# A change to a kernel

A Trainium2 kernel in raw Bass. Each change is traced through the code before it is run; then its result is given, and at the end why.

## The inputs

From the reference program:

~~~python
D_MODEL = 1024
BATCH = 1
SEQ = 1024
DEPTH = 1
N_META = 16
HG_HEADS = 8
HG_DK = 128
HG_DV = D_MODEL // HG_HEADS
HG_KWIDTH = HG_HEADS * HG_DK
HG_VWIDTH = HG_HEADS * HG_DV
CHUNK = 64
SUB = 16
POOL_WINDOWS = (2, 4, 8, 16)
POOL_GROUPS = len(POOL_WINDOWS)
POOL_WIDTH = D_MODEL
POOL_GDIM = POOL_WIDTH // POOL_GROUPS
EPS = 1e-6
IN_SIZES = (HG_KWIDTH, HG_KWIDTH, HG_VWIDTH, HG_VWIDTH, POOL_WIDTH, POOL_WIDTH, D_MODEL, D_MODEL)
IN_COLS = sum(IN_SIZES)
kernel_name = 'hybrid_hgrn2_pool_block'
_drawn_inputs = setup_inputs
def setup_inputs(seed: int = 0) -> dict:
    key = jax.random.key(seed)
    ks = jax.random.split(key, 13)
    nrm = jax.random.normal
    d = D_MODEL
    f32 = jnp.float32
    return {
        'x': nrm(ks[0], (BATCH, SEQ, d), f32),
        'meta_tokens': nrm(ks[1], (N_META, d), f32),
        'norm_w': 1.0 + 0.02 * nrm(ks[2], (DEPTH, d), f32),
        'w_in': nrm(ks[3], (DEPTH, d, IN_COLS), f32) * d ** -0.5,
        'b_in': 0.01 * nrm(ks[4], (DEPTH, IN_COLS), f32),
        'lb_logits': 0.1 * nrm(ks[5], (DEPTH + 1, HG_KWIDTH), f32),
        'hg_norm_w': 1.0 + 0.02 * nrm(ks[6], (DEPTH, HG_VWIDTH), f32),
        'pool_w': nrm(ks[7], (DEPTH, POOL_GROUPS, POOL_GDIM, POOL_GDIM), f32) * POOL_GDIM ** -0.5,
        'pool_scale': 1.0 + 0.02 * nrm(ks[8], (DEPTH, POOL_WIDTH), f32),
        'w_down_hg': nrm(ks[9], (DEPTH, HG_VWIDTH, d), f32) * HG_VWIDTH ** -0.5,
        'w_down_pool': nrm(ks[10], (DEPTH, POOL_WIDTH, d), f32) * POOL_WIDTH ** -0.5,
        'w_out': nrm(ks[11], (DEPTH, d, d), f32) * d ** -0.5,
        'final_norm_w': 1.0 + 0.02 * nrm(ks[12], (d,), f32),
    }
def setup_inputs(seed=0):
    import zlib
    import numpy as np
    out = dict(_drawn_inputs(seed))
    spreads = {}
    factors = {'meta_tokens': 4.583,
     'norm_w': 3.662,
     'b_in': 6.119,
     'hg_norm_w': 8.0,
     'pool_scale': 8.0,
     'final_norm_w': 2.89}
    for name, (base, spread) in spreads.items():
        noise = np.random.default_rng([zlib.crc32(name.encode()), seed]).standard_normal(out[name].shape)
        drawn = base * np.exp(spread * noise) if base else spread * noise
        out[name] = jnp.asarray(drawn.astype(out[name].dtype))
    for name, factor in factors.items():
        out[name] = (out[name] * factor).astype(out[name].dtype)
    return out
~~~

## The kernel

This version passes the check below. Parts that the changes do not touch are left out, as marked.

~~~python
from contextlib import ExitStack
import concourse.bass as bass
from concourse import mybir
ALU = mybir.AluOpType
ACT = mybir.ActivationFunctionType
AX = mybir.AxisListType
F32 = mybir.dt.float32
F32R = mybir.dt.float32r
U8 = mybir.dt.uint8
ds = bass.ds
P = 128
D = 1024
NK = D // P
SEQ = 1024
META = 16
L = META + SEQ
HEADS = 8
CHUNKS = SEQ // P
LEVELS = 7
HALF = 512
WINDOWS = (2, 4, 8, 16)
EPS = 1e-6
Q, F, V, G, U, PG, MH, MP = range(8)
WITH_META = ((0, 348), (348, 346), (694, 346))
# ... lines 25 to 30 stand in the diff
def stream_order():
    order = []
    for j in range(HEADS):
        order += [("in", 8 * F + j), ("in", 8 * V + j), ("in", 8 * Q + j)]
        if j:
# ... lines 36 to 49 left out
def first_unit(j):
    return 0 if isinstance(j, int) and j == 0 else j * 10 - 2
def first_block(j):
    return 0 if isinstance(j, int) and j == 0 else j * 4 - 1
class Steps:
    def __init__(self, eng, sem):
        self.eng, self.sem, self.base, self.n = eng, sem, 0, 0
    def mark(self, instruction):
        instruction.then_inc(self.sem, 1)
        self.n += 1
    def settle(self):
        self.eng.wait_ge(self.sem, self.base + self.n)
    def enter(self, i, i0, per):
        self.start = self.base + self.n
        self.base, self.n = (i - i0) * per + self.start, 0
    def leave(self, per, times):
        assert self.n == per, (self.n, per)
        self.base, self.n = self.start + per * times, 0
def hybrid_block(nc, x, meta, norm_w, wstream, pool_w, b_in, lb_logits, hg_norm_w, pool_scale, final_norm_w, out):
    names = ExitStack()
# ... lines 70 to 76 stand in the diff
            "state_done", "o_mm", "o_squared", "o_mean", "o_rstd", "o_normed", "o_tr", "a_done", "gate_done",
            "smp_stored0", "smp_stored1", "part_made", "part_stored0", "part_stored1",
            "pooled_done", "pgate_done", "pw_loaded", "pw_hi_done", "pw_lo_done", "c_done",
            "spill_loaded0", "spill_loaded1", "merged_done",
            "fnw_loaded", "xr_loaded0", "xr_loaded1", "z_done", "z_squared", "z_mean", "z_rstd",
            "row_done", "row_stored0", "row_stored1", "vec_step", "act_step",
        ]
        S = {n: names.enter_context(nc.semaphore(n)) for n in sem_names}
        here = [16512]
        def at(name, shape, dtype, offset=None):
            size = 4 if dtype != U8 else 1
            for n in shape[1:]:
                size *= n
            if offset is None:
                offset = here[0]
                here[0] += (size + 31) // 32 * 32
            return nc.alloc_sbuf_tensor_at(name, shape, dtype, offset=offset), offset
        h_hi, _ = at("h_hi", [P, NK, L], F32R)
        h_lo, _ = at("h_lo", [P, NK, L], F32R)
        a_hi, a_hi_at = at("a_hi", [P, NK, SEQ], F32R)
        a_lo, a_lo_at = at("a_lo", [P, NK, SEQ], F32R)
        raw, _ = at("raw", [P, 2, D], F32)
        w_hi, _ = at("w_hi", [P, 2, D], F32R)
        w_lo, _ = at("w_lo", [P, 2, D], F32R)
        bias, _ = at("bias", [P, 8, 8], F32)
        cur, _ = at("cur", [P, 3, 8], F32)
        lb, _ = at("lb", [P, HEADS], F32)
        one_minus_lb, _ = at("one_minus_lb", [P, HEADS], F32)
        hgw, _ = at("hgw", [P, HEADS], F32)
        psc, _ = at("psc", [P, NK], F32)
        logits, _ = at("logits", [P, 2, HEADS], F32)
        lexp, _ = at("lexp", [P, 2, HEADS], F32)
        lmax, _ = at("lmax", [P, HEADS], F32)
        x_ss, _ = at("x_ss", [P, 16], F32)
        x_ms, _ = at("x_ms", [P, 16], F32)
        x_rs, _ = at("x_rs", [P, 16], F32)
        o_ss, _ = at("o_ss", [P, CHUNKS], F32)
        o_ms, _ = at("o_ms", [P, CHUNKS], F32)
        o_rs, _ = at("o_rs", [P, CHUNKS], F32)
        minus_half, _ = at("minus_half", [P, 16], F32)
        ones, _ = at("ones", [P, 8], F32)
        ident, _ = at("ident", [P, P], F32)
        top = here[0]
        fg, _ = at("fg", [P, L], F32)
        sn, _ = at("sn", [P, L], F32)
        qr, _ = at("qr", [P, SEQ], F32)
        vt, _ = at("vt", [P, L], F32)
        gt, _ = at("gt", [P, SEQ], F32)
        gs, _ = at("gs", [P, HALF], F32)
        qt, _ = at("qt", [P, SEQ], F32)
        kt, _ = at("kt", [P, L], F32)
        tree, _ = at("tree", [P, L], F32)
        vv, _ = at("vv", [P, SEQ], F32)
        vm, _ = at("vm", [META, P], F32)
# ... lines 131 to 138 stand in the diff
        last = 4 * (NK - 1) * SEQ
        att, _ = at("att", [P, SEQ], F32, a_hi_at + last)
        ek, _ = at("ek", [P, SEQ], F32, a_lo_at + last)
        xin, _ = at("xin", [P, 3, D], F32, a_hi_at)
        nw, _ = at("nw", [P, D], F32, a_hi_at + 12288)
        hrow, _ = at("hrow", [P, 2, D], F32, a_hi_at + 16384)
        xsq, _ = at("xsq", [P, D], F32, a_hi_at + 24576)
        here[0] = top
        sm, _ = at("sm", [P, 2, HALF], F32)
        yb, _ = at("yb", [P, 2, HALF], F32)
        part, _ = at("part", [P, 2, HALF], F32)
        here[0] = top
        uu, _ = at("uu", [P, 2, L], F32)
        pool_a, _ = at("pool_a", [P, L], F32)
        pool_b, _ = at("pool_b", [P, L], F32)
        p_hi, _ = at("p_hi", [P, 2, SEQ], F32R)
        p_lo, _ = at("p_lo", [P, 2, SEQ], F32R)
        pg, _ = at("pg", [P, 2, SEQ], F32)
        pgs, _ = at("pgs", [P, HALF], F32)
        mx, _ = at("mx", [P, 2, HALF], F32)
        pw, _ = at("pw", [P, 512], F32)
        pw_hi, _ = at("pw_hi", [P, 512], F32R)
        pw_lo, _ = at("pw_lo", [P, 512], F32R)
# ... lines 162 to 164 left out
        sp_in, _ = at("sp_in", [P, 2, HALF], F32)
        pt_in, _ = at("pt_in", [P, 2, HALF], F32)
        mg, _ = at("mg", [P, 2, HALF], F32)
        wo0_hi, _ = at("wo0_hi", [P, NK, HALF], F32R)
        wo0_lo, _ = at("wo0_lo", [P, NK, HALF], F32R)
        assert here[0] <= 229368, here[0]
        zz, _ = at("zz", [P, CHUNKS, HALF], F32, a_hi_at + 16384)
        z1, _ = at("z1", [P, 2, HALF], F32, a_lo_at + 16384)
        xr, _ = at("xr", [P, 2, HALF], F32, a_lo_at + 20480)
        ob, _ = at("ob", [P, 2, HALF], F32, a_lo_at + 24576)
        fnw, _ = at("fnw", [P, D], F32, a_lo_at + 28672)
        row, _ = at("row", [P, 2, D], F32, yp_at)
        z_ss, _ = at("z_ss", [P, 2, CHUNKS], F32, yp_at + 8192)
        z_ms, _ = at("z_ms", [P, CHUNKS], F32, yp_at + 8320)
        z_rs, _ = at("z_rs", [P, CHUNKS], F32, yp_at + 8352)
        zsq, _ = at("zsq", [P, HALF], F32, yp_at + 8448)
        wo1_hi = a_hi[:, :, :].rearrange("p k t -> p (k t)")[:, 0:NK * HALF].rearrange("p (k n) -> p k n", k=NK)
        wo1_lo = a_lo[:, :, :].rearrange("p k t -> p (k t)")[:, 0:NK * HALF].rearrange("p (k n) -> p k n", k=NK)
        acc = [names.enter_context(nc.psum_tensor(f"acc{n}", [P, HALF], F32)) for n in range(4)]
        lev = names.enter_context(nc.psum_tensor("lev", [P, HALF], F32))
        misc = [names.enter_context(nc.psum_tensor(f"misc{n}", [P, HALF], F32)) for n in range(2)]
# ... lines 186 to 199 left out
        def level_view(t, m, h):
            return t.rearrange("p (b h j) -> p b h j", h=2, j=1 << m)[:, :, h, :]
# ... lines 202 to 210 left out
        def _(sp):
            sp.dma_start(xin[0:META, 0, :], meta[:, :]).then_inc(x_loaded[0], 16)
# ... lines 213 to 216 left out
            for i in range(3, CHUNKS + 1):
                sp.wait_ge(S["h_row"], i - 2)
# ... lines 219 to 229 left out
        def _(pool):
            steps = Steps(pool, S["pool_step"])
            steps.mark(pool.memset(ident[:, :], 0.0))
            steps.mark(pool.memset(minus_half[:, :], -0.5))
            steps.mark(pool.memset(ones[:, :], 1.0))
# ... lines 235 to 260 stand in the diff
            with pool.Fori(0, HEADS - 1) as r:
                o_rstd(r)
            def store_smp(n, u):
                for h in range(2):
                    pool.wait_ge(S["acc_read"], u + h + 1)
# ... lines 266 to 271 left out
            with pool.Fori(0, NK) as n:
                for h in range(2):
                    pool.wait_ge(S["part_made"], n * 2 + (h + 1))
                    pool.dma_start(part_dram[n, h], part[:, h, :]).then_inc(part_stored[h], 16)
            for h in range(2):
                pool.wait_ge(part_stored[h], 16 * NK)
                pool.wait_ge(smp_stored[h], 16 * NK)
# ... lines 279 to 282 left out
            pool.wait_ge(S["c_done"], 16)
# ... lines 284 to 288 left out
            with pool.Fori(1, NK) as n:
                for h in range(2):
                    pool.wait_ge(S["merged_done"], n * 2 + (h - 1))
                    load_spills(n, h)
            pool.wait_ge(S["acc_done"], U_OUT)
            pool.dma_start(fnw[:, :], final_norm_w[0:1, :].to_broadcast([P, D])).then_inc(S["fnw_loaded"], 16)
# ... lines 295 to 312 left out
        def _(act):
# ... lines 314 to 316 left out
            for dst, src in params:
                act.dma_start(dst, src).then_inc(S["params_loaded"], 16)
            act.dma_start(nw[:, :], norm_w[0:1, :].to_broadcast([P, D])).then_inc(S["norm_row_loaded"], 16)
            def split_hi(b, slot, free, dst=None, left=None):
                if left is not None:
                    act.wait_ge(S["acc_read"], left)
                act.wait_ge(raw_loaded[slot], b * 8 + (16 - 8 * slot))
                after(act, S["acc_done"], free)
                src = raw[:, slot, :] if dst is None else raw[:, slot, :].rearrange("p (k n) -> p k n", k=2)
                act.activation(w_hi[:, slot, :] if dst is None else dst, src, ACT.Copy).then_inc(S["w_hi_ready"], 1)
            def square_x(i):
                rows = tile_of(i)[0]
# ... lines 329 to 331 left out
                act.activation(xsq[0:rows, :], xin[0:rows, i % 3, :], ACT.Square,
                               accum_out=x_ss[0:rows, i:i + 1]).then_inc(S["x_squared"], 1)
            def h_high(i):
                rows, col = tile_of(i)
                act.wait_ge(S["h_tr"], i + 1)
                for q in range(2):
# ... lines 338 to 345 stand in the diff
            h_high(0)
            square_x(2)
            h_high(1)
# ... lines 349 to 356 stand in the diff
                    one = ds(m, 1) if not isinstance(m, int) else slice(m, m + 1)
                    steps.mark(act.activation(cur[:, row:row + 1, :], bias[:, one, :], ACT.Copy, scale=scale))
                copied(0, n, 1.0)
                if negate:
                    copied(1, n, -1.0)
                if before is not None:
                    copied(2, before, 1.0)
                steps.settle()
            def leave(u, bank, dst, n, func, part=None, row=0):
# ... lines 366 to 380 stand in the diff
            def leave_g(r, u, k):
                after(act, S["a_done"], r * 2)
                after(act, S["gate_done"], r * 2 + k)
                leave(u + 8 + k, BANKS10[8 + k], gt[:, k * HALF:(k + 1) * HALF], HALF, ACT.Identity, G, 2)
                act.activation(gs[:, :], acc[BANKS10[8 + k]][:, :], ACT.Sigmoid, bias=cur[:, 2, G:G + 1]) \
                    .then_inc(S["acc_read"], 1)
            def leave_gm(n, u, banks):
                act.wait_ge(S["acc_read"], u)
                biases(n, HEADS - 1)
                for h in range(2):
                    after(act, smp_stored[h], 16 * n)
                    leave(u + h, banks[h], gm[:, h, :], HALF, ACT.Sigmoid, MP) \
                        .then_inc(S["acc_read"], 1)
            def copy_v(r):
# ... lines 395 to 397 left out
                act.activation(vm[:, :], small[0:META, VM], ACT.Copy).then_inc(S["v_copied"], 1)
            def copy_k(r):
                act.wait_ge(S["k_tr"], r + 1)
                for q in range(2):
                    act.activation(ek[:, q * HALF:(q + 1) * HALF], misc[q][:, :], ACT.Copy)
                act.activation(km[:, :], small[0:META, KM], ACT.Copy).then_inc(S["k_copied"], 1)
            def square_o(r):
                act.wait_ge(S["o_mm"], r + 1)
                for q in range(2):
                    ins = act.activation(ek[:, q * HALF:(q + 1) * HALF], misc[q][:, :], ACT.Square)
# ... lines 408 to 420 stand in the diff
                split_hi(b + 1, 0, u, left=u)
# ... lines 422 to 431 stand in the diff
                leave_q(u, 1, BANKS10)
                split_hi(b + 4, 1, u + 8)
                leave_g(r, u, 0)
                square_o(r)
# ... lines 436 to 457 left out
            def mix_body(n, free):
# ... lines 459 to 461 left out
                for h in range(2):
                    after(act, S["part_made"], free + h)
                    leave(u + h, h, sm[:, h, :], HALF, ACT.Sigmoid, MH).then_inc(S["acc_read"], 1)
                split_hi(b + 2, 0, u + 2)
                for h in range(2):
                    leave(u + 2 + h, 2 + h, yb[:, h, :], HALF, ACT.Copy).then_inc(S["acc_read"], 1)
# ... lines 468 to 472 left out
            for h in range(2):
                act.wait_ge(part_stored[h], 16 * NK)
                act.wait_ge(smp_stored[h], 16 * NK)
            def pool_body(g):
# ... lines 477 to 480 left out
                for k in range(3):
                    c0, n = WITH_META[k]
                    leave(u + k, BANKS14[k], uu[:, 0, c0:c0 + n], n, ACT.Identity, U) \
                        .then_inc(S["acc_read"], 1)
                split_hi(b + 2, 0, u + 3)
                for k in range(3):
                    c0, n = WITH_META[k]
                    leave(u + 3 + k, BANKS14[3 + k], uu[:, 1, c0:c0 + n], n, ACT.Identity, U, 2) \
                        .then_inc(S["acc_read"], 1)
                split_hi(b + 3, 1, u + 6)
                act.wait_ge(S["pw_loaded"], g * 16 + 16)
                act.activation(pw_hi[:, :], pw[:, :], ACT.Copy).then_inc(S["pw_hi_done"], 1)
                after(act, S["c_done"], g * 4)
                for k in range(4):
# ... lines 495 to 500 left out
                    act.activation(pgs[:, :], acc[BANKS14[6 + k]][:, :], ACT.Sigmoid, bias=cur[:, row, PG:PG + 1]) \
                        .then_inc(S["acc_read"], 1)
                for k in range(4):
                    after(act, S["c_done"], g * 4 + (k - 1))
                    leave(u + 10 + k, BANKS14[10 + k], mx[:, k % 2, :], HALF, ACT.Copy).then_inc(S["acc_read"], 1)
# ... lines 506 to 510 left out
            act.wait_ge(S["c_done"], 16)
            def down_block(n, bank, split):
                split()
                for h in range(2):
                    after(act, S["merged_done"], n * 2 + (h - 1))
                    leave(n * 2 + (U_DOWN + h), bank + h, yp[:, h, :], HALF, ACT.Copy).then_inc(S["acc_read"], 1)
            down_block(0, 0, lambda: split_hi(BLK_DOWN + 1, 1, U_DOWN))
            down_block(1, 2, lambda: split_hi(BLK_DOWN + 2, 0, U_DOWN + 2))
            with act.Fori(1, NK // 2 - 1) as i:
# ... lines 520 to 530 stand in the diff
                if v:
                    act.wait_ge(S["z_squared"], v)
                src = zz[:, t, :] if n == 0 else z1[:, t % 2, :]
                act.activation(zsq[:, :], src, ACT.Square, accum_out=z_ss[:, n, t:t + 1]).then_inc(S["z_squared"], 1)
            for q in range(4):
                split_hi(BLK_OUT + 4 + q, q % 2, U_OUT, wo1_hi[:, 2 * q:2 * q + 2, :])
            act.wait_ge(S["merged_done"], 2 * NK)
            for v in range(2 * CHUNKS):
                after(act, S["z_done"], v - 1)
                leave(U_OUT + v, v % 4, ob[:, v % 2, :], HALF, ACT.Copy).then_inc(S["acc_read"], 1)
                if v:
                    square_z(v - 1)
            square_z(2 * CHUNKS - 1)
        @block.tensor
        def _(pe):
            def three(out_ap, lhs, rhs, first, final):
                pairs = ((lhs[0], rhs[0]), (lhs[0], rhs[1]), (lhs[1], rhs[0]))
# ... lines 548 to 558 stand in the diff
                if part == 1:
                    ins.then_inc(S["acc_done"], 1)
            def unit(u, bank, slot, rhs, cols):
                for part in range(2):
                    half_unit(u, bank, slot, rhs, cols, part)
            def weights(b):
                pe.wait_ge(S["w_lo_ready"], b + 1)
            def h_transposes(i):
                rows = tile_of(i)[0]
                pe.wait_ge(S["h_row"], i + 1)
                after(pe, S["h_lo_done"], i - 1)
                for k in range(NK):
                    o = (k % 4) * P
                    ins = pe.transpose(h_banks[i % 2][k // 4][:, o:o + rows], hrow[0:rows, i % 2, k * P:(k + 1) * P],
                                       ident[0:rows, 0:rows])
                ins.then_inc(S["h_tr"], 1)
            def v_transposes(r):
                pe.wait_ge(S["acc_read"], first_unit(r) + 6)
# ... lines 577 to 580 left out
                pe.transpose(small[0:META, VM], vt[:, 0:META], ident[:, :]).then_inc(S["v_tr"], 1)
            def diagonal(r):
                pe.wait_ge(S["prepared"], r + 1)
                pe.wait_ge(S["v_copied"], r + 1)
                for c in range(CHUNKS):
                    pe.matmul(small[:, c:c + 1], ek[:, c * P:(c + 1) * P], ones[:, 0:1], start=True, stop=True)
# ... lines 587 to 595 stand in the diff
                pe.wait_ge(S["level_done"], r * LEVELS + LEVELS)
                after(pe, S["a_done"], r * 2)
                for c in range(CHUNKS):
                    pe.transpose(misc[c // 4][:, (c % 4) * P:(c % 4 + 1) * P],
                                 kt[:, META + c * P:META + (c + 1) * P], ident[:, :])
                pe.transpose(small[0:META, KM], kt[:, 0:META], ident[:, :]).then_inc(S["k_tr"], 1)
            def k_times_v(r):
                pe.wait_ge(S["k_copied"], r + 1)
                pe.matmul(small[:, KVM], km[:, :], vm[:, :], start=True, stop=True)
                for c in range(CHUNKS - 1):
                    s = slice(c * P, (c + 1) * P)
                    ins = pe.matmul(misc[c // 4][:, (c % 4) * P:(c % 4 + 1) * P], ek[:, s], vv[:, s],
                                    start=True, stop=True)
                ins.then_inc(S["kv_mm"], 1)
            def outputs(r):
                pe.wait_ge(S["state_done"], r + 1)
                for c in range(CHUNKS):
# ... lines 613 to 615 left out
                    ins = pe.matmul(dst, att[:, s], vv[:, s], start=False, stop=True)
                ins.then_inc(S["o_mm"], 1)
            def o_transposes(r, v_next):
# ... lines 619 to 621 left out
                for c in range(CHUNKS):
                    ins = pe.transpose(misc[c // 4][:, (c % 4) * P:(c % 4 + 1) * P], on[:, c * P:(c + 1) * P],
                                       ident[:, :])
                ins.then_inc(S["o_tr"], 1)
# ... lines 626 to 636 stand in the diff
                elif pos == 16:
                    k_times_v(r)
                elif pos == 18:
                    outputs(r)
# ... lines 641 to 655 stand in the diff
                    for k, c in enumerate(cols):
                        for part in range(2):
                            stage(2 * (u0 + k) + part, j - 1, o_before)
                            if k == 0 and part == 0:
                                weights(b + blk)
# ... lines 661 to 685 left out
            with pe.Fori(0, 4) as g:
# ... lines 687 to 693 left out
                for k in range(4):
                    o, c0 = k // 2, (k % 2) * HALF
                    pe.wait_ge(S["acc_read"], u + (8 + k))
                    for i in range(2):
                        w = slice(i * 256 + o * P, i * 256 + (o + 1) * P)
# ... lines 699 to 718 stand in the diff
        @block.vector
# ... lines 720 to 731 stand in the diff
                dve.tensor_scalar(x_ms[0:rows, i:i + 1], x_ss[0:rows, i:i + 1], 1.0 / D, EPS, ALU.mult, ALU.add) \
                    .then_inc(S["x_mean"], 1)
            def h_row(i):
                rows = tile_of(i)[0]
                dve.wait_ge(S["x_rstd"], i + 1)
                after(dve, S["h_tr"], i - 1)
                dve.scalar_tensor_tensor(hrow[0:rows, i % 2, :], xin[0:rows, i % 3, :], x_rs[0:rows, i:i + 1],
                                         nw[0:rows, :], ALU.mult, ALU.mult).then_inc(S["h_row"], 1)
            def h_low(i):
                rows, col = tile_of(i)
                dve.wait_ge(S["h_hi_done"], i + 1)
                for q in range(2):
                    src = h_banks[i % 2][q][:, :].rearrange("p (k t) -> p k t", k=4)[:, :, 0:rows]
                    ks, ts = slice(4 * q, 4 * q + 4), slice(col, col + rows)
                    ins = dve.tensor_tensor(h_lo[:, ks, ts], src, h_hi[:, ks, ts].bitcast(F32), ALU.subtract)
                ins.then_inc(S["h_lo_done"], 1)
            def split_lo(b, slot, dst=None, hi=None):
                dve.wait_ge(S["w_hi_ready"], b + 1)
                src = raw[:, slot, :]
                if dst is None:
                    dst, hi = w_lo[:, slot, :], w_hi[:, slot, :]
                else:
                    src = src.rearrange("p (k n) -> p k n", k=2)
# ... lines 755 to 772 stand in the diff
            steps.mark(dve.reciprocal(lmax[:, :], lmax[:, :]))
            steps.settle()
# ... lines 775 to 786 stand in the diff
            def diagonal():
                data = small[:, 0:CHUNKS].rearrange("p (c o) -> p c o", o=1).to_broadcast([P, CHUNKS, P])
                keep = dmask[:, :].rearrange("p (o t) -> p o t", o=1).to_broadcast([P, CHUNKS, P])
                steps.mark(dve.copy_predicated(att[:, :].rearrange("p (c t) -> p c t", t=P), keep, data))
            def level(r, m):
                now, x0 = tree_at(m)
                up, _ = tree_at(m + 1)
                pairs = now if m <= 3 else now[:, x0:]
                pairs = pairs.rearrange("p (b h) -> p b h", h=2)
                dve.wait_ge(S["level_mm"], r * LEVELS + m + 1)
                steps.mark(dve.tensor_tensor(up, pairs[:, :, 0], pairs[:, :, 1], ALU.mult))
                j = 1 << m
                if m == 0:
                    diagonal()
                    steps.settle()
                keys = kt[:, :] if m <= 3 else kt[:, META:L]
# ... lines 803 to 811 stand in the diff
                    .then_inc(S["level_done"], 1)
                steps.settle()
            def states(r):
                dve.wait_ge(S["kv_mm"], r + 1)
                decay, _ = tree_at(LEVELS)
                steps.mark(dve.tensor_copy(st[:, 0:P], small[:, KVM]))
                for c in range(CHUNKS - 1):
                    steps.settle()
                    ins = dve.scalar_tensor_tensor(st[:, (c + 1) * P:(c + 2) * P], st[:, c * P:(c + 1) * P],
# ... lines 821 to 824 left out
                ins.then_inc(S["state_done"], 1)
            def normalise_o(r):
# ... lines 827 to 831 left out
                for q in range(2):
                    rs = o_rs[:, 4 * q:4 * q + 4].rearrange("p (c o) -> p c o", o=1).to_broadcast([P, 4, P])
                    ins = dve.tensor_tensor(on[:, q * HALF:(q + 1) * HALF].rearrange("p (c d) -> p c d", d=P),
                                            misc[q][:, :].rearrange("p (c d) -> p c d", d=P), rs, ALU.mult)
                ins.then_inc(S["o_normed"], 1)
            def gate(r, u, k):
                dve.wait_ge(S["acc_read"], u + (9 + k))
# ... lines 839 to 841 left out
            def gated_o(r):
                dve.wait_ge(S["gate_done"], r * 2 + 2)
                dve.wait_ge(S["o_tr"], r + 1)
                for q in range(2):
# ... lines 846 to 850 left out
                    dve.tensor_tensor(a_hi[:, ds(r, 1), s], o, g, ALU.mult)
                    steps.mark(dve.tensor_tensor(pr, o, g, ALU.mult))
                    steps.settle()
                    dve.tensor_tensor(a_lo[:, ds(r, 1), s], pr, a_hi[:, ds(r, 1), s].bitcast(F32), ALU.subtract) \
# ... lines 855 to 860 stand in the diff
                split_lo(b + 1, 0)
                level(r, 0)
                if o_before:
                    gated_o(r - 1)
                level(r, 1)
                level(r, 2)
                split_lo(b + 2, 1)
                level(r, 3)
                level(r, 4)
                level(r, 5)
# ... lines 871 to 881 stand in the diff
                head_body(j, True)
            steps.leave(PER_HEAD, HEADS - 2)
            r, u, b = HEADS - 1, first_unit(HEADS), first_block(HEADS)
            prepare(r)
            split_lo(b + 1, 0)
# ... lines 887 to 906 left out
            def mix_body(n, stored):
# ... lines 908 to 910 left out
                for h in range(2):
                    dve.wait_ge(S["acc_read"], u + (3 + h))
                    after(dve, part_stored[h], stored)
                    dve.tensor_tensor(part[:, h, :], sm[:, h, :], yb[:, h, :], ALU.mult).then_inc(S["part_made"], 1)
# ... lines 915 to 917 left out
            def pooled(g, k, u):
                w, src = WINDOWS[g], uu[:, k, :]
                dve.wait_ge(S["acc_read"], u + 3 * (k + 1))
# ... lines 921 to 936 left out
            def pool_gate(g, k, u):
                dve.wait_ge(S["acc_read"], u + 7 + k)
# ... lines 939 to 942 left out
            for g in range(4):
# ... lines 944 to 958 left out
                for k in range(4):
                    n, s = 2 * g + k // 2, slice((k % 2) * HALF, (k % 2 + 1) * HALF)
                    dve.wait_ge(S["acc_read"], u + 11 + k)
# ... lines 962 to 967 left out
                    dve.tensor_tensor(a_lo[:, n, s], tmp, a_hi[:, n, s].bitcast(F32), ALU.subtract) \
                        .then_inc(S["c_done"], 1)
            def merge(n, h):
                dve.wait_ge(S["acc_read"], n * 2 + (U_DOWN + h + 1))
                dve.wait_ge(spill_loaded[h], n * 32 + 32)
                s = slice(META + h * HALF, META + (h + 1) * HALF)
                one, hh = ds(n, 1), slice(h, h + 1)
                steps.mark(dve.tensor_tensor(mg[:, hh, :], yp[:, hh, :], sp_in[:, hh, :], ALU.mult))
                steps.settle()
                dve.tensor_tensor(h_hi[:, one, s], mg[:, hh, :], pt_in[:, hh, :], ALU.add)
                steps.mark(dve.tensor_tensor(mg[:, hh, :], mg[:, hh, :], pt_in[:, hh, :], ALU.add))
                steps.settle()
                dve.tensor_tensor(h_lo[:, one, s], mg[:, hh, :], h_hi[:, one, s].bitcast(F32), ALU.subtract) \
                    .then_inc(S["merged_done"], 1)
            PER_PAIR = 8
            with dve.Fori(0, NK // 2 - 1) as i:
                steps.enter(i, 0, PER_PAIR)
                for s in range(2):
                    split_lo(i * 2 + (BLK_DOWN + s + 1), 1 - s)
                    for h in range(2):
# ... lines 988 to 1000 stand in the diff
            def z_of(v):
                n, t = divmod(v, CHUNKS)
                return zz[:, t, :] if n == 0 else z1[:, t % 2, :]
            def add_residual(v):
                dve.wait_ge(S["acc_read"], U_OUT + v + 1)
# ... lines 1006 to 1008 left out
            def finish_rows(t):
# ... lines 1010 to 1017 left out
                for n in range(2):
                    s = slice(n * HALF, (n + 1) * HALF)
                    ins = dve.scalar_tensor_tensor(row[:, t % 2, s], z_of(n * CHUNKS + t), z_rs[:, one], fnw[:, s],
                                                   ALU.mult, ALU.mult)
                ins.then_inc(S["row_done"], 1)
# ... lines 1023 to 1062 left out
~~~

## The check

Each version is built for the chip and then run in the instruction-level simulator with its race detector on. The run must end, and the outputs must be finite and agree with the reference within bounds. A version can fail by a data race, a semaphore race, a deadlock, NaN or inf, wrong values, a read of memory that it has not written, or a refusal by the build. The simulator fills memory that was never written with NaN and refuses most reads of bytes that still belong to an earlier tile.

## Change 1, to the kernel above

~~~diff
--- before.py
+++ after.py
@@ -25,6 +25,7 @@
 NO_META = ((META, HALF), (META + HALF, HALF))
 BLK_TAIL, BLK_MIX, BLK_POOL, BLK_DOWN, BLK_OUT, BLKS = 36, 40, 56, 72, 80, 88
 U_TAIL, U_MIX, U_POOL, U_DOWN, U_OUT, UNITS = 88, 96, 128, 184, 200, 216
+LEVEL_AT = (2, 4, 7, 9, 10, 12, 13)
 BANKS8 = (0, 1, 2, 3, 0, 1, 2, 3)
 BANKS10 = (0, 1, 2, 0, 1, 2, 0, 1, 2, 3)
 BANKS14 = (0, 1, 2, 3, 0, 1, 2, 3, 0, 1, 2, 0, 1, 3)
@@ -70,7 +71,7 @@
     with names:
         sem_names = [
             "params_loaded", "norm_row_loaded", "x_loaded0", "x_loaded1", "x_loaded2", "raw_loaded0", "raw_loaded1",
-            "lb_shifted", "lb_exp", "consts_made", "masks_made", "pool_step",
+            "lb_shifted", "lb_exp", "consts_made", "masks_made", "masks_spread", "pool_step",
             "x_squared", "x_mean", "x_rstd", "h_row", "h_tr", "h_hi_done", "h_lo_done",
             "w_hi_ready", "w_lo_ready", "acc_done", "acc_read",
             "prepared", "v_tr", "v_copied", "level_mm", "level_done", "k_tr", "k_copied", "kv_mm",
@@ -131,8 +132,9 @@
         km, _ = at("km", [META, P], F32)
         st, st_at = at("st", [P, SEQ], F32)
         on, _ = at("on", [P, SEQ], F32, st_at)
-        prod, _ = at("prod", [P, HALF], F32)
-        mask, _ = at("mask", [P, LEVELS, HALF], U8)
+        prod, prod_at = at("prod", [P, HALF], F32)
+        mask1, _ = at("mask1", [P, LEVELS - 1, 64], F32, prod_at)
+        mask, _ = at("mask", [P, LEVELS - 1, HALF], U8)
         dmask, _ = at("dmask", [P, P], U8)
         gm, _ = at("gm", [P, 2, HALF], F32)
         assert here[0] <= 229368, here[0]
@@ -235,26 +237,27 @@
             steps.settle()
             pool.affine_select(out=ident[:, :], in_=ident[:, :], compare_op=ALU.not_equal, fill=1.0, base=0,
                                pattern=[[-1, P]], channel_multiplier=1).then_inc(S["consts_made"], 1)
+            steps.mark(pool.memset(mask1[:, :, :], 1.0))
+            steps.settle()
+            for m in range(LEVELS - 1):
+                w, per = 2 << m, 64 >> m
+                view = mask1[:, m, :].rearrange("p (b j) -> p b j", b=per)
+                steps.mark(pool.affine_select(out=view, in_=view, compare_op=ALU.is_ge, fill=0.0, base=0,
+                                              pattern=[[-w, per], [0, 1 << m]], channel_multiplier=1))
+            steps.settle()
+            for m in range(LEVELS - 1):
+                w, per = 2 << m, 64 >> m
+                view = mask1[:, m, :].rearrange("p (b j) -> p b j", b=per)
+                steps.mark(pool.affine_select(out=view, in_=view, compare_op=ALU.is_ge, fill=0.0, base=(1 << m) - 1,
+                                              pattern=[[w, per], [0, 1 << m]], channel_multiplier=-1))
+            steps.settle()
+            pool.wait_ge(S["consts_made"], 1)
+            pool.tensor_copy(dmask[:, :], ident[:, :]).then_inc(S["masks_made"], 1)
             for i in range(CHUNKS + 1):
                 rows = tile_of(i)[0]
                 pool.wait_ge(S["x_mean"], i + 1)
                 pool.tensor_tensor(x_rs[0:rows, i:i + 1], x_ms[0:rows, i:i + 1], minus_half[0:rows, 0:1],
                                    ALU.pow).then_inc(S["x_rstd"], 1)
-            pool.wait_ge(S["consts_made"], 1)
-            pool.tensor_copy(dmask[:, :], ident[:, :]).then_inc(S["masks_made"], 1)
-            for m in range(LEVELS):
-                w, per = 2 << m, 64 >> m
-                steps.mark(pool.memset(prod[:, :], 1.0))
-                steps.settle()
-                view = prod[:, :].rearrange("p (c b j) -> p c b j", c=CHUNKS, b=per)
-                steps.mark(pool.affine_select(out=view, in_=view, compare_op=ALU.is_ge, fill=0.0, base=0,
-                                              pattern=[[0, CHUNKS], [-w, per], [0, 1 << m]], channel_multiplier=1))
-                steps.settle()
-                steps.mark(pool.affine_select(out=view, in_=view, compare_op=ALU.is_ge, fill=0.0, base=(1 << m) - 1,
-                                              pattern=[[0, CHUNKS], [w, per], [0, 1 << m]], channel_multiplier=-1))
-                steps.settle()
-                pool.tensor_copy(mask[:, m, :], prod[:, :]).then_inc(S["masks_made"], 1)
-                pool.wait_ge(S["masks_made"], m + 2)
             def o_rstd(r):
                 pool.wait_ge(S["o_mean"], r + 1)
                 pool.tensor_tensor(o_rs[:, :], o_ms[:, :], minus_half[:, 0:CHUNKS], ALU.pow).then_inc(S["o_rstd"], 1)
@@ -338,8 +341,6 @@
                     src = h_banks[i % 2][q][:, :].rearrange("p (k t) -> p k t", k=4)[:, :, 0:rows]
                     ins = act.activation(h_hi[:, 4 * q:4 * q + 4, col:col + rows], src, ACT.Copy)
                 ins.then_inc(S["h_hi_done"], 1)
-            act.wait_ge(S["lb_shifted"], 1)
-            act.activation(lexp[:, :, :], lexp[:, :, :], ACT.Exp).then_inc(S["lb_exp"], 1)
             square_x(0)
             split_hi(0, 0, 0)
             square_x(1)
@@ -349,8 +350,8 @@
             split_hi(1, 1, 0)
             for i in range(3, CHUNKS + 1):
                 square_x(i)
-                h_high(i - 1)
-            h_high(CHUNKS)
+                if i < CHUNKS:
+                    h_high(i - 1)
             act.wait_ge(S["params_loaded"], 64)
             def biases(n, before=None, negate=False):
                 def copied(row, m, scale):
@@ -366,15 +367,14 @@
                 act.wait_ge(S["acc_done"], u + 1)
                 b = 0.0 if part is None else cur[:, row, part:part + 1]
                 return act.activation(dst, acc[bank][:, 0:n], func, bias=b)
-            def leave_f(u, k):
+            def leave_f(u, k, bank):
                 c0, n = WITH_META[k]
-                leave(u + k, BANKS10[k], fg[:, c0:c0 + n], n, ACT.Sigmoid, F)
-                act.activation(sn[:, c0:c0 + n], acc[BANKS10[k]][:, 0:n], ACT.Sigmoid, bias=cur[:, 1, F:F + 1],
+                leave(u, bank, fg[:, c0:c0 + n], n, ACT.Sigmoid, F)
+                act.activation(sn[:, c0:c0 + n], acc[bank][:, 0:n], ACT.Sigmoid, bias=cur[:, 1, F:F + 1],
                                scale=-1.0).then_inc(S["acc_read"], 1)
-            def leave_v(u, k, banks):
+            def leave_v(u, k, bank):
                 c0, n = WITH_META[k]
-                leave(u + 3 + k, banks[3 + k], vt[:, c0:c0 + n], n, ACT.Identity, V) \
-                    .then_inc(S["acc_read"], 1)
+                leave(u, bank, vt[:, c0:c0 + n], n, ACT.Identity, V).then_inc(S["acc_read"], 1)
             def leave_q(u, k, banks):
                 leave(u + 6 + k, banks[6 + k], qr[:, k * HALF:(k + 1) * HALF], HALF, ACT.Identity, Q) \
                     .then_inc(S["acc_read"], 1)
@@ -408,13 +408,21 @@
                 ins.then_inc(S["o_squared"], 1)
             biases(0, negate=True)
             for k in range(3):
-                leave_f(0, k)
-            split_hi(2, 0, 3)
-            for k in range(3):
-                leave_v(0, k, BANKS8)
+                leave_f(2 * k, k, BANKS8[2 * k])
+                leave_v(2 * k + 1, k, BANKS8[2 * k + 1])
+                if k == 0:
+                    h_high(CHUNKS - 1)
+                    h_high(CHUNKS)
+                    act.wait_ge(S["lb_shifted"], 1)
+                    act.activation(lexp[:, :, :], lexp[:, :, :], ACT.Exp).then_inc(S["lb_exp"], 1)
+            split_hi(2, 0, 5)
             split_hi(3, 1, 6)
             for k in range(2):
                 leave_q(0, k, BANKS8)
+            act.wait_ge(S["masks_made"], 1)
+            src = mask1[:, :, :].rearrange("p m (o t) -> p m o t", o=1).to_broadcast([P, LEVELS - 1, CHUNKS, 64])
+            act.activation(mask[:, :, :].rearrange("p m (c t) -> p m c t", c=CHUNKS), src, ACT.Copy) \
+                .then_inc(S["masks_spread"], 1)
             def head_body(j):
                 r, u, b = j - 1, first_unit(j), first_block(j)
                 copy_v(r)
@@ -422,10 +430,10 @@
                 biases(j, r, negate=True)
                 act.wait_ge(S["level_done"], r * LEVELS + 1)
                 for k in range(3):
-                    leave_f(u, k)
+                    leave_f(u + k, k, BANKS10[k])
                 split_hi(b + 2, 1, u + 3)
                 for k in range(3):
-                    leave_v(u, k, BANKS10)
+                    leave_v(u + 3 + k, k, BANKS10[3 + k])
                 split_hi(b + 3, 0, u + 6)
                 leave_q(u, 0, BANKS10)
                 copy_k(r)
@@ -520,11 +528,17 @@
                 for s in range(2):
                     down_block(i * 2 + s, 2 * s,
                                lambda: split_hi(i * 2 + (BLK_DOWN + s + 1), 1 - s, i * 4 + (U_DOWN + 2 * s)))
-            down_block(NK - 2, 0, lambda: split_hi(BLK_OUT - 1, 1, U_OUT - 4))
-            def split_out():
-                for q in range(4):
-                    split_hi(BLK_OUT + q, q % 2, 0, wo0_hi[:, 2 * q:2 * q + 2, :])
-            down_block(NK - 1, 2, split_out)
+            def split_out(q):
+                split_hi(BLK_OUT + q, q % 2, 0, wo0_hi[:, 2 * q:2 * q + 2, :])
+            def split_last():
+                split_hi(BLK_OUT - 1, 1, U_OUT - 4)
+                split_out(0)
+                split_out(1)
+            def split_rest():
+                split_out(2)
+                split_out(3)
+            down_block(NK - 2, 0, split_last)
+            down_block(NK - 1, 2, split_rest)
             def square_z(v):
                 n, t = divmod(v, CHUNKS)
                 act.wait_ge(S["z_done"], v + 1)
@@ -548,11 +562,13 @@
                 for n, (a, b) in enumerate(pairs):
                     ins = pe.matmul(out_ap, a, b, start=first and n == 0, stop=final and n == 2)
                 return ins
-            def half_unit(u, bank, slot, rhs, cols, part):
+            def half_unit(u, bank, slot, rhs, cols, part, late=None):
                 c0, n = cols
                 if part == 0:
                     after(pe, S["acc_read"], u - 2)
                 for k in range(4 * part, 4 * part + 4):
+                    if late is not None and k == late[0]:
+                        pe.wait_ge(late[1], late[2])
                     w = slice(k * P, (k + 1) * P)
                     ins = three(acc[bank][:, 0:n], (w_hi[:, slot, w], w_lo[:, slot, w]),
                                 (rhs[0][:, k, c0:c0 + n], rhs[1][:, k, c0:c0 + n]), k == 0, k == NK - 1)
@@ -587,9 +603,10 @@
             def level(r, m):
                 if m:
                     pe.wait_ge(S["level_done"], r * LEVELS + m)
+                rows = P if m < LEVELS - 1 else P // 2
                 for c in range(CHUNKS):
                     q = level_view(qt[:, c * P:(c + 1) * P], m, 1)
-                    ins = pe.matmul(lev[:, c * 64:(c + 1) * 64], kt[:, META + c * P:META + (c + 1) * P], q,
+                    ins = pe.matmul(lev[0:rows, c * 64:(c + 1) * 64], kt[:, META + c * P:META + c * P + rows], q,
                                     start=True, stop=True)
                 ins.then_inc(S["level_mm"], 1)
             def k_transposes(r):
@@ -626,11 +643,11 @@
             def stage(pos, r, o_before):
                 if pos == 0:
                     v_transposes(r)
-                elif pos in (1, 3, 5, 7, 9, 11, 13):
-                    if pos == 1:
+                elif pos in LEVEL_AT:
+                    if pos == LEVEL_AT[0]:
                         diagonal(r)
-                    level(r, pos // 2)
-                elif pos == 2 and o_before:
+                    level(r, LEVEL_AT.index(pos))
+                elif pos == 3 and o_before:
                     o_transposes(r - 1, True)
                 elif pos == 15:
                     k_transposes(r)
@@ -641,15 +658,17 @@
             hs, aa = (h_hi, h_lo), (a_hi, a_lo)
             head_blocks = ((0, WITH_META), (3, WITH_META), (6, NO_META), (8, NO_META))
             pe.wait_ge(S["consts_made"], 1)
-            for blk, (u0, cols) in enumerate(head_blocks[:3]):
-                for k, c in enumerate(cols):
-                    if blk == 0:
-                        for i in ((0, 1, 2, 3), (4, 5, 6), (7, 8))[k]:
-                            h_transposes(i)
-                        pe.wait_ge(S["h_lo_done"], (4, 7, 9)[k])
+            for k, cols in enumerate(WITH_META):
+                for i in ((0, 1, 2, 3), (4, 5, 6), (7, 8))[k]:
+                    h_transposes(i)
+                pe.wait_ge(S["h_lo_done"], (4, 7, 9)[k])
+                for blk in range(2):
                     if k == 0:
                         weights(blk)
-                    unit(u0 + k, BANKS8[u0 + k], blk % 2, hs, c)
+                    unit(2 * k + blk, BANKS8[2 * k + blk], blk, hs, cols)
+            weights(2)
+            for k, cols in enumerate(NO_META):
+                unit(6 + k, BANKS8[6 + k], 0, hs, cols)
             def head_body(j, o_before):
                 u, b = first_unit(j), first_block(j)
                 for blk, (u0, cols) in enumerate(head_blocks):
@@ -699,20 +718,25 @@
                         ins = three(acc[BANKS14[10 + k]][:, :], (pw_hi[:, w], pw_lo[:, w]),
                                     (p_hi[:, i, c0:c0 + HALF], p_lo[:, i, c0:c0 + HALF]), i == 0, i == 1)
                     ins.then_inc(S["acc_done"], 1)
-            pe.wait_ge(S["c_done"], 16)
+            pe.wait_ge(S["c_done"], 12)
             with pe.Fori(0, NK // 2) as i:
                 for s in range(2):
                     weights(i * 2 + (BLK_DOWN + s))
                     for h in range(2):
-                        unit(i * 4 + (U_DOWN + 2 * s + h), 2 * s + h, s, aa, (h * HALF, HALF))
-            pe.wait_ge(S["merged_done"], 2 * NK)
+                        for part in range(2):
+                            half_unit(i * 4 + (U_DOWN + 2 * s + h), 2 * s + h, s, aa, (h * HALF, HALF), part,
+                                      (6, S["c_done"], 16))
+            pe.wait_ge(S["merged_done"], 2 * NK - 2)
             for n, wo in enumerate(((wo0_hi, wo0_lo), (wo1_hi, wo1_lo))):
-                weights(BLK_OUT + 4 * n + 3)
                 for t in range(CHUNKS):
                     v = n * CHUNKS + t
                     pe.wait_ge(S["acc_read"], U_OUT + v - 2)
                     s = slice(META + t * P, META + (t + 1) * P)
                     for k in range(NK):
+                        if t == 0 and k % 2 == 0:
+                            weights(BLK_OUT + 4 * n + k // 2)
+                        if v in (0, 4) and k == NK - 1:
+                            pe.wait_ge(S["merged_done"], 2 * NK - 1 + v // 4)
                         ins = three(acc[v % 4][:, :], (h_hi[:, k, s], h_lo[:, k, s]), (wo[0][:, k, :], wo[1][:, k, :]),
                                     k == 0, k == NK - 1)
                     ins.then_inc(S["acc_done"], 1)
@@ -720,12 +744,6 @@
         def _(dve):
             steps = Steps(dve, S["vec_step"])
             steps.mark(dve.memset(att[:, :], 0.0))
-            dve.wait_ge(S["params_loaded"], 64)
-            steps.mark(dve.tensor_tensor(lmax[:, :], logits[:, 0, :], logits[:, 1, :], ALU.max))
-            steps.settle()
-            for n in range(2):
-                ins = dve.tensor_tensor(lexp[:, n, :], logits[:, n, :], lmax[:, :], ALU.subtract)
-            ins.then_inc(S["lb_shifted"], 1)
             def x_mean(i):
                 rows = tile_of(i)[0]
                 dve.wait_ge(S["x_squared"], i + 1)
@@ -755,18 +773,23 @@
                 dve.tensor_tensor(dst, src, hi.bitcast(F32), ALU.subtract).then_inc(S["w_lo_ready"], 1)
             x_mean(0)
             dve.wait_ge(S["norm_row_loaded"], 16)
-            h_row(0)
-            x_mean(1)
-            h_row(1)
-            split_lo(0, 0)
-            h_low(0)
-            for i in range(2, CHUNKS + 1):
-                x_mean(i)
+            for i in range(CHUNKS + 1):
                 h_row(i)
-                h_low(i - 1)
+                if i < CHUNKS:
+                    x_mean(i + 1)
+                if i == 1:
+                    split_lo(0, 0)
+                if i:
+                    h_low(i - 1)
                 if i == 3:
                     split_lo(1, 1)
             h_low(CHUNKS)
+            dve.wait_ge(S["params_loaded"], 64)
+            steps.mark(dve.tensor_tensor(lmax[:, :], logits[:, 0, :], logits[:, 1, :], ALU.max))
+            steps.settle()
+            for n in range(2):
+                ins = dve.tensor_tensor(lexp[:, n, :], logits[:, n, :], lmax[:, :], ALU.subtract)
+            ins.then_inc(S["lb_shifted"], 1)
             dve.wait_ge(S["lb_exp"], 1)
             steps.mark(dve.tensor_tensor(lmax[:, :], lexp[:, 0, :], lexp[:, 1, :], ALU.add))
             steps.settle()
@@ -775,12 +798,13 @@
             steps.mark(dve.tensor_tensor(lb[:, :], lexp[:, 0, :], lmax[:, :], ALU.mult))
             steps.settle()
             steps.mark(dve.tensor_scalar(one_minus_lb[:, :], lb[:, :], -1.0, 1.0, ALU.mult, ALU.add))
-            dve.wait_ge(S["masks_made"], LEVELS + 1)
-            def prepare(r):
-                dve.wait_ge(S["acc_read"], first_unit(r) + 8)
+            def prepare_gates(r, u):
+                dve.wait_ge(S["acc_read"], u)
                 one = ds(r, 1)
                 steps.mark(dve.tensor_scalar(kt[:, :], sn[:, :], one_minus_lb[:, one], None, ALU.mult))
                 steps.mark(dve.tensor_scalar(fg[:, :], fg[:, :], one_minus_lb[:, one], lb[:, one], ALU.mult, ALU.add))
+            def prepare(r):
+                dve.wait_ge(S["acc_read"], first_unit(r) + 8)
                 steps.settle()
                 steps.mark(dve.tensor_tensor(ek[:, :], qr[:, :], kt[:, META:L], ALU.mult))
                 dve.tensor_tensor(qt[:, :], qr[:, :], fg[:, META:L], ALU.mult).then_inc(S["prepared"], 1)
@@ -803,9 +827,12 @@
                 nb = (L if m <= 3 else SEQ) >> (m + 1)
                 ks = level_view(keys, m, 0)
                 dve.tensor_tensor(ks, ks, pairs[:, :, 1:2].to_broadcast([P, nb, j]), ALU.mult)
-                steps.mark(dve.copy_predicated(level_view(att[:, :], m, 1),
-                                               mask[:, m, :].rearrange("p (b j) -> p b j", j=j),
-                                               lev[:, :].rearrange("p (b j) -> p b j", j=j)))
+                a, p = level_view(att[:, :], m, 1), lev[:, :].rearrange("p (b j) -> p b j", j=j)
+                if m < LEVELS - 1:
+                    keep = mask[:, m, :].rearrange("p (b j) -> p b j", j=j)
+                    steps.mark(dve.copy_predicated(a, keep, p))
+                else:
+                    steps.mark(dve.tensor_copy(a[0:P // 2], p[0:P // 2]))
                 queries = now[:, x0:].rearrange("p (b h) -> p b h", h=2)
                 qs = level_view(qt[:, :], m, 1)
                 dve.tensor_tensor(qs, qs, queries[:, :, 0:1].to_broadcast([P, SEQ >> (m + 1), j]), ALU.mult) \
@@ -855,6 +882,8 @@
                         .then_inc(S["a_done"], 1)
             split_lo(2, 0)
             split_lo(3, 1)
+            steps.settle()
+            prepare_gates(0, 6)
             def head_body(j, o_before):
                 r, u, b = j - 1, first_unit(j), first_block(j)
                 prepare(r)
@@ -871,11 +900,13 @@
                 split_lo(b + 3, 0)
                 level(r, 6)
                 states(r)
+                prepare_gates(j, u + 3)
                 split_lo(b + 4, 1)
                 gate(r, u, 0)
                 normalise_o(r)
                 gate(r, u, 1)
             PER_HEAD = 3 + 1 + 2 * LEVELS + (CHUNKS - 1) + 1 + 2
+            dve.wait_ge(S["masks_spread"], 1)
             head_body(1, False)
             with dve.Fori(2, HEADS) as j:
                 steps.enter(j, 2, PER_HEAD)
@@ -988,13 +1019,12 @@
                         merge(i * 2 + s, h)
             steps.leave(PER_PAIR, NK // 2 - 1)
             split_lo(BLK_OUT - 1, 1)
-            for h in range(2):
-                merge(NK - 2, h)
-            for q in range(4):
-                ks = slice(2 * q, 2 * q + 2)
-                split_lo(BLK_OUT + q, q % 2, wo0_lo[:, ks, :], wo0_hi[:, ks, :])
-            for h in range(2):
-                merge(NK - 1, h)
+            for n in range(NK - 2, NK):
+                for q in range(2 * (n - NK + 2), 2 * (n - NK + 3)):
+                    ks = slice(2 * q, 2 * q + 2)
+                    split_lo(BLK_OUT + q, q % 2, wo0_lo[:, ks, :], wo0_hi[:, ks, :])
+                for h in range(2):
+                    merge(n, h)
             for q in range(4):
                 ks = slice(2 * q, 2 * q + 2)
                 split_lo(BLK_OUT + 4 + q, q % 2, wo1_lo[:, ks, :], wo1_hi[:, ks, :])
~~~

### Trace

1. Hunks in order.
- `LEVEL_AT` and semaphore `masks_spread` are added.
- `mask1` (6×64 F32) overlays `prod`; `mask` loses one level.
- Pool builds compact masks before the `x_rstd` loop.
- ACT: the `lb_exp` activation and `h_high(7)`, `h_high(8)` move later. `leave_f`/`leave_v` take a unit and a bank. The first head interleaves F and V. ACT spreads the masks.
- ACT `split_out` is halved over the last two down blocks.
- PE: `half_unit` gains `late`; level 6 uses 64 rows; stage positions move; the first units are reordered; the `c_done`, `merged_done` and `weights` waits are refined.
- DVE: the lb work moves; `prepare` is split into `prepare_gates` and `prepare`; level 6 uses `tensor_copy`; the output `split_lo` calls are interleaved with merges.

2. Masks. `mask1` takes 6·64·4 = 1536 bytes inside `prod`'s 2048. For m=2: w=8, per=16, 4 columns each, so 64. The first select keeps p ≥ 8b, the second p ≤ 8b+3. These are the left-half keys of each block, identical for every chunk, so the spread over 8 chunks gives the old mask. The passes are separated by `steps.settle()`, and another settle precedes the copy that raises `masks_made`. ACT waits for 1 and then raises `masks_spread`; DVE waits on that before `head_body(1, False)`, so both `dmask` and `mask` are written before their reads. Can DVE overwrite `prod` while ACT still reads `mask1`? The printed DVE work before that wait names no `prod`. The operand is F32 SBUF to U8 SBUF on ScalarE with three free dimensions, within the four step/count pairs that the Trainium skill gives an operand.

3. Level 6. For m=6, w=128, the old mask kept p<64. The matmul now takes `kt[:, META+c*P : +64]` into `lev[0:64]`, and `tensor_copy(a[0:64], p[0:64])` writes the same elements. Rows 64 to 127 of those columns come from other levels and from the initial `memset`. No unwritten `lev` row is read. One mark replaces one mark.

4. Prologue, for a cycle. Pool does its masks without waiting on another engine. DVE trip 0 is `h_row(0)`, `x_mean(1)`; trip i is `h_row(i)`, `x_mean(i+1)`, `h_low(i-1)`. `x_mean(i+1)` needs `square_x(i+1)`, which ACT issues after `h_high(i-1)`. That needs `h_tr` = i, from `h_row(i-1)` and `h_lo_done` ≥ i-2, both earlier on DVE. At i=5, `h_high(4)` needs PE past units 0 and 1: `h_lo_done` 4 comes in trip 4, and `weights(1)` from `split_lo(1,1)` in trip 3. ACT's `split_hi(1, 1, 0)` precedes its loop. No cycle here.

5. End of the prologue. DVE's `h_low(7)` needs `h_high(7)`, issued after `leave_f(0)` and `leave_v(1)`, hence `acc_done` 2. PE has that after tiles 0..3. Units 2 and 3 need `h_lo_done` 7, fed by `h_high(6)` in ACT's loop. Unit 3 needs `acc_read` 1. `h_transposes(8)` needs `h_row` 9, and `h_row(8)` comes before `h_low(7)` on DVE; it also needs `h_lo_done` 7. DVE raises `lb_shifted` only after `h_low(8)`, and ACT waits for it after `h_high(8)`. It all unwinds.

6. First-head slots. Blocks 0 and 1 stay resident in slots 0 and 1. Slot 0 is last read by unit 4, so `split_hi(2, 0, 5)` is exact; slot 1 by unit 5, so 6 is exact. Banks 0,1,2,3,0,1,2,3 recur after four units, and unit u waits for `acc_read` u-2, so unit 4 waits for 2 and needs 1. Does unit 3's bank 3 meet `h_banks`? That definition is in omitted lines. Four accumulators, `lev`, two `misc` and `small` are named, so four others exist, but the line cannot be checked.

7. Stages. Levels stand at 2,4,7,9,10,12,13, with `o_transposes` at 3 after level 0. DVE runs level 0, `gated_o`, levels 1 and 2, `split_lo(b+2)`, levels 3 to 5, `split_lo(b+3)`, level 6. `split_hi(b+2, 1, u+3)` needs units done by position 5; `split_hi(b+3, 0, u+6)` needs position 11. Position 9 needs level 2, position 12 level 4, and position 15 waits for all seven. ACT's wait for level 0 precedes only leaves first needed by unit 3, at position 6.

8. `prepare_gates(j, u + 3)` overwrites `kt` and `fg` during head r. Is `kt` still being transposed? `states(r)` waits for `kv_mm`, which follows `k_copied`, which follows `k_tr`. `fg` was already replaced by ACT after level 0. All three `leave_f` give u+3. The next `sn` write waits for level 0 of head j, behind `prepare`'s settle. For head 0, units 0..5 give `acc_read` 6, and a settle covers `one_minus_lb`. Marks per body stay 1+2, as the former 3, so `PER_HEAD` holds; the last trip prepares gates for r=7 and `prepare(7)` follows.

9. Down projection. `c_done` 12 covers groups 0 to 2, rows n=0..5; k=6 waits for 16 before reading rows 6 and 7. Starting early, unit 184 in bank 0 waits for `acc_read` 182, and the last user, unit 181, is read by then. Bank 1: 183 against unit 182. Bank 2: 184 against 180. Bank 3: 185 against 183. DVE's remaining `c_done` work needs no down unit.

10. Output weights. ACT splits 79, 80, 81, then leaves n=6; DVE does 79, then 80, 81, then merge 6; then 82, 83 and n=7 on both. Block 79 replaces 77 (units 194, 195), so `U_OUT - 4` = 196 is right. `merge(5,1)` needs `acc_read` 196, already left before `split_last`. The raw reloads sit in omitted lines, but block order is unchanged.

11. Output matmuls. `merged_done` 14 gives rows 0..6. At v=0, k=7 waits for 15 (tiles 0..3), v=4 for 16. `weights(BLK_OUT + 4 * n + k // 2)` covers `wo` rows 2q and 2q+1 before each use. Bank waits 198, 199, 200, 201 for v=0..3 need 197, 198, 199, 200.

12. Weighing. No printed line leaves an access unordered or a wait unmet. The riskiest new access is the early `kt` write in `prepare_gates`, closed by `dve.wait_ge(S["kv_mm"], r + 1)`. What stays open is the unseen `h_banks`. The forecast is a pass.

Verdict before the run: it passes the check (chance of passing: 80 in 100).

### Result

The version passed the check.

## Why change 1 passed

A near version deadlocked:

~~~text
DeadlockException: Deadlock detected!
simulate(): machine quiescent with 12 timeline(s) still parked — deadlock:
  Core 0: DVE waits for ACT, ACT waits for PE, PE waits for DVE.
  The program has branches, so an instruction said to be still to come may never run.
  Core 0: DVE is stuck at I-4130 (EventSemaphore, just before kernel.py:773): masks_spread (Sem111) is 0 and must be >= 1. ACT I-499 (Activation, kernel.py:424) would add 1, but comes 2 instructions after I-495, where ACT is stuck.
[cut]
~~~

From that version to this one:

~~~diff
--- before.py
+++ after.py
@@ -799,8 +799,6 @@
             steps.settle()
             steps.mark(dve.tensor_scalar(one_minus_lb[:, :], lb[:, :], -1.0, 1.0, ALU.mult, ALU.add))
-            dve.wait_ge(S["masks_spread"], 1)
             def prepare_gates(r, u):
                 dve.wait_ge(S["acc_read"], u)
-                dve.wait_ge(S["masks_spread"], 1)
                 one = ds(r, 1)
                 steps.mark(dve.tensor_scalar(kt[:, :], sn[:, :], one_minus_lb[:, one], None, ALU.mult))
@@ -885,4 +883,5 @@
             split_lo(2, 0)
             split_lo(3, 1)
+            steps.settle()
             prepare_gates(0, 6)
             def head_body(j, o_before):
@@ -908,4 +907,5 @@
                 gate(r, u, 1)
             PER_HEAD = 3 + 1 + 2 * LEVELS + (CHUNKS - 1) + 1 + 2
+            dve.wait_ge(S["masks_spread"], 1)
             head_body(1, False)
             with dve.Fori(2, HEADS) as j:
~~~

The easiest place to break is where DVE waits for `masks_spread`. ACT raises it only after its two first-head `leave_q(0, k, BANKS8)` calls. Those wait for units 6 and 7, which PE runs after `weights(2)`, that is `w_lo_ready` at least 3. The third increment comes from DVE's own `split_lo(2, 0)`. DVE must therefore issue that split before it waits for the masks.

In this version `dve.wait_ge(S["masks_spread"], 1)` stands directly before `head_body(1, False)`, after `split_lo(2, 0)` and `split_lo(3, 1)`, and still ahead of the first printed read of `mask`, in `level`.

The near version waited right after the `one_minus_lb` step, ahead of both splits. Its message shows the circle: DVE waits for ACT, ACT for PE, PE for DVE, with `masks_spread` at 0 and the increment in ACT I-499, after I-495. The message does not print what I-495 waits for; likely it is a `leave_q` wait. The second near-version wait, inside `prepare_gates`, came after the splits at its first call, so the first one is the trap: the message puts the stuck wait just before kernel.py:773, which by the hunk headers is the last line of `split_lo`. The rule, that an in-order engine must not wait ahead of its own work that leads to the increment, follows from the code and the message.

The trace in hindsight. The forecast was right. Step 2 came nearest: it noted that the DVE wait precedes `head_body(1, False)`, but used this only to order the mask reads and DVE's writes of `prod`. No step followed `masks_spread` back through `leave_q`, units 6 and 7, and `weights(2)` to `split_lo(2, 0)`, so the risk that the near version shows was not closed. Step 5 stops at `lb_shifted`, and step 12 named `kt` as the riskiest write instead. The doubt in step 6 over `h_banks`, and that in step 10 over the raw reloads, rested on left-out lines; the pass shows no conflict there in the simulator and settles nothing about the chip.

To carry over. When a new semaphore wait is added or moved on an engine, follow its increment back through the other engines, and check that every instruction of the waiting engine on that path is issued before the wait.
